# A change to a kernel

A Trainium2 kernel in raw Bass. Each change is traced through the code before it is run; then its result is given, and at the end why.

## The inputs

From the reference program:

~~~python
D_MODEL = 1024
BATCH = 1
SEQ = 512
DEPTH = 1
DEC_BATCH = 1
DEC_SEQ = 64
PAST_LEN = 512
CHUNK = 64
N_META = 16
RET_HEADS = 4
RET_DK = 64
RET_DV = 128
SWA_HEADS = 8
SWA_KV_HEADS = 2
SWA_HD = 64
WINDOW = 128
ROPE_THETA = 10000.0
N_GROUPS = 4
EXPERTS_PER_GROUP = 8
N_EXPERTS = N_GROUPS * EXPERTS_PER_GROUP
TOP_K_IN_GROUP = 2
EXPERT_FF = 256
EPS = 1e-6
NEG_INF = -1e30
RET_Q = RET_HEADS * RET_DK
RET_V = RET_HEADS * RET_DV
SWA_Q = SWA_HEADS * SWA_HD
SWA_KV = SWA_KV_HEADS * SWA_HD
MIX_WIDTH = RET_V + SWA_Q
IN_WIDTH = 2 * RET_Q + 2 * RET_V + SWA_Q + 2 * SWA_KV
SPLIT_POINTS = (RET_Q, 2 * RET_Q, 2 * RET_Q + RET_V, 2 * RET_Q + 2 * RET_V,
                2 * RET_Q + 2 * RET_V + SWA_Q, 2 * RET_Q + 2 * RET_V + SWA_Q + SWA_KV)
kernel_name = "hymba_retention_swa_hmoe_stream_step"
_drawn_inputs = setup_inputs
def setup_inputs(seed: int = 0) -> dict:
    key = jax.random.key(seed)
    ks = jax.random.split(key, 20)
    def nrm(k, shape, scale):
        return jax.random.normal(k, shape, jnp.float32) * scale
    return {
        "x_prompt": nrm(ks[0], (BATCH, SEQ, D_MODEL), 1.0),
        "x_sample": nrm(ks[1], (DEC_BATCH, DEC_SEQ, D_MODEL), 1.0),
        "cache_ret_state": nrm(ks[2], (DEPTH, DEC_BATCH, RET_HEADS, RET_DK, RET_DV), 0.1),
        "cache_swa_k": nrm(ks[3], (DEPTH, DEC_BATCH, WINDOW, SWA_KV_HEADS, SWA_HD), 1.0),
        "cache_swa_v": nrm(ks[4], (DEPTH, DEC_BATCH, WINDOW, SWA_KV_HEADS, SWA_HD), 1.0),
        "meta_tokens": nrm(ks[5], (N_META, D_MODEL), 1.0),
        "norm1_g": 1.0 + nrm(ks[6], (DEPTH, D_MODEL), 0.01),
        "w_in": nrm(ks[7], (DEPTH, D_MODEL, IN_WIDTH), D_MODEL ** -0.5),
        "q_norm_g": 1.0 + nrm(ks[8], (DEPTH, SWA_HD), 0.01),
        "k_norm_g": 1.0 + nrm(ks[9], (DEPTH, SWA_HD), 0.01),
        "ret_norm_g": 1.0 + nrm(ks[10], (DEPTH, RET_V), 0.01),
        "attn_sinks": nrm(ks[11], (DEPTH, SWA_HEADS), 0.5),
        "w_out": nrm(ks[12], (DEPTH, MIX_WIDTH, D_MODEL), MIX_WIDTH ** -0.5),
        "norm2_g": 1.0 + nrm(ks[13], (DEPTH, D_MODEL), 0.01),
        "w_group": nrm(ks[14], (DEPTH, D_MODEL, N_GROUPS), D_MODEL ** -0.5),
        "w_expert": nrm(ks[15], (DEPTH, D_MODEL, N_EXPERTS), D_MODEL ** -0.5),
        "w_gate": nrm(ks[16], (DEPTH, N_EXPERTS, D_MODEL, EXPERT_FF), D_MODEL ** -0.5),
        "w_up": nrm(ks[17], (DEPTH, N_EXPERTS, D_MODEL, EXPERT_FF), D_MODEL ** -0.5),
        "w_down": nrm(ks[18], (DEPTH, N_EXPERTS, EXPERT_FF, D_MODEL), EXPERT_FF ** -0.5),
    }
def setup_inputs(seed=0):
    import zlib
    import numpy as np
    out = dict(_drawn_inputs(seed))
    spreads = {}
    factors = {'norm1_g': 3.028,
     'q_norm_g': 8.0,
     'k_norm_g': 5.223,
     'ret_norm_g': 2.754,
     'attn_sinks': 8.0,
     'norm2_g': 3.124}
    for name, (base, spread) in spreads.items():
        noise = np.random.default_rng([zlib.crc32(name.encode()), seed]).standard_normal(out[name].shape)
        drawn = base * np.exp(spread * noise) if base else spread * noise
        out[name] = __import__('jax').numpy.asarray(drawn.astype(out[name].dtype))
    for name, factor in factors.items():
        out[name] = (out[name] * factor).astype(out[name].dtype)
    return out
~~~

## The kernel

This version passes the check below. Parts that the changes do not touch are left out, as marked.

~~~python
from contextlib import ExitStack
import numpy as np
import concourse.bass as bass
from concourse import mybir
ALU = mybir.AluOpType
ACT = mybir.ActivationFunctionType
F32 = mybir.dt.float32
F32R = mybir.dt.float32r
I32 = mybir.dt.int32
AX_X = mybir.AxisListType.X
P = 128
D = 1024
KD = D // P
SEQ, DEC, NMETA = 512, 64, 16
T_TOK = SEQ + DEC
T_ALL = T_TOK + NMETA
NT = 5
TAIL = 4
# ... lines 19 to 21 left out
QH, HD = 8, 64
# ... lines 23 to 26 left out
NG, EPG = 4, 8
NE = NG * EPG
NPAIR = NE // 2
FF = 256
CAP = 64
LEVELS = T_TOK // CAP
PER_LEVEL = 17
EPS = 1e-6
NEG = -1e30
OFF = 64.0
C_RQK, C_RV, C_RG, C_SQ, C_SKV = 0, 512, 1024, 1536, 2048
CHUNKS = [(C_SKV, 256), (C_SQ, 512), (C_RQK, 512), (C_RV, 512), (C_RG, 512)]
SKV, SQ, RQK, RV, RG = range(5)
RING = 4
OUT_K = [4, 5, 6, 7, 0, 1, 2, 3]
ORDER = [TAIL, 0, 1, 2, 3]
UNITS = [(t, g, hh) for t in ORDER for g in range(2) for hh in range(2)]
RUNITS = [(t, par) for t in ORDER for par in range(2)]
OUT0 = len(CHUNKS)
def plan():
    slots = KD * (len(CHUNKS) + 2)
    before = [[] for _ in range(slots)]
# ... lines 49 to 61 stand in the diff
    for n in range(len(UNITS)):
        s = u0 + n
        before[s + 1].append(("norm", n))
        before[s + 2].insert(0, ("pT", n))
        after[s + 2].append(("value", n))
        after[s].append(("score", n))
    for i, t in enumerate(ORDER):
        after[KD * RG + i].append(("rT", t))
    for par in range(2):
        after[KD * RG + NT + par].append(("meta_state", par))
    tail = [[] for _ in range(len(RUNITS) + 3)]
    for m, (t, par) in enumerate(RUNITS):
        if m > 1:
            tail[m].append(("rn", m - 2))
        if m:
            tail[m].append(("ro", m - 1))
        tail[m].append(("ra", m))
        if m > 1:
            tail[m].append(("rm", m - 2))
    n = len(RUNITS)
    tail[n] += [("rn", n - 2), ("ro", n - 1), ("rm", n - 2)]
    tail[n + 1] += [("rn", n - 1), ("rm", n - 1)]
    lone = KD * OUT0 + 4
    first = lone - 2
    for s in range(first, lone):
        after[s] += tail[s - first]
    tail[-1].append(("states_out",))
    for t in range(NT):
        s = KD * (OUT0 + 1) + t
        after[s].append(("square", 0, t))
        after[s].append(("hT", 0, t))
        after[s + 1].append(("logit", 0, t))
    order = []
    for s in range(slots):
        if s == lone:
            for x in tail[lone - first:]:
                order += x
        order += before[s] + [("piece", s // KD, s % KD)] + after[s]
    for t in range(NT):
        order += [("evict", OUT0 + 1, t), ("square", 1, t), ("hT", 1, t)]
        if t:
            order.append(("logit", 1, t - 1))
    order.append(("logit", 1, NT - 1))
    free, held, steps = [0, 1, 2], {}, []
    last = {"kT": "kT", "qT": "qT", "rT": "rT", "meta_state": "meta_state", "score": "value", "ra": "rm",
            "hT": "logit"}
    unit = {"score": "u", "norm": "u", "pT": "u", "value": "u", "ra": "r", "ro": "r", "rn": "r", "rm": "r"}
    for x in order:
# ... lines 110 to 113 left out
        steps.append(x + (bank,))
        if kind in last.values() and key in held:
            free.append(held.pop(key))
    return steps
def rows_of(t):
    return P if t < TAIL else DEC + NMETA
def out_rows(t):
    return P if t < TAIL else DEC
def constants():
    p = np.arange(P)
    at, cols = {}, []
    def put(name, a):
# ... lines 126 to 128 left out
        cols.append(a)
# ... lines 130 to 139 left out
    half = HD // 2
# ... lines 141 to 146 left out
    step = np.stack([p, np.where(p < DEC, p, p - DEC)], 0)[..., None] + 1.0
# ... lines 148 to 153 left out
    put("token", np.where(tok < T_TOK, tok, 0))
    put("expert_row0", np.tile(np.arange(NE) * CAP, (P, 1)))
    put("pair_row0", np.tile(np.arange(NE) % 2 * CAP, (P, 1)))
    return np.ascontiguousarray(np.concatenate(cols, 1)), at
def root_steps(eng, step, x, tmp):
    u, y, a = tmp[:, 0], tmp[:, 1], tmp[:, 2]
    step(eng.tensor_scalar(y.bitcast(I32), x.bitcast(I32), -0.5, float(0x5F1FFFF9), ALU.mult, ALU.add))
    step(eng.tensor_tensor(a, y, y, ALU.mult))
    step(eng.tensor_tensor(a, a, x, ALU.mult))
    step(eng.tensor_scalar(a, a, -0.703952253, 0.703952253 * 2.38924456, ALU.mult, ALU.add))
# ... lines 164 to 166 left out
    step(eng.tensor_scalar(a, u, 0.375, -1.25, ALU.mult, ALU.add))
    step(eng.tensor_tensor(a, a, u, ALU.mult))
    step(eng.tensor_scalar(a, a, 1.875, None, ALU.add))
    step(eng.tensor_tensor(y, a, y, ALU.mult))
    return y
def stream_step(nc, consts, x_prompt, x_sample, cache_ret_state, cache_swa_k, cache_swa_v,
# ... lines 173 to 178 left out
    hn_d = nc.dram_tensor("hn_d", [T_TOK, D], F32, kind="Internal").ap()
    y_d = nc.dram_tensor("y_d", [LEVELS * NE * CAP, D], F32, kind="Internal").ap()
# ... lines 181 to 186 left out
    with ExitStack() as ctx:
        def sb(name, shape, dt=F32):
            return ctx.enter_context(nc.sbuf_tensor(name, shape, dt))
# ... lines 190 to 204 left out
        qk_g = sb("qk_g", [P, 2, HD])
        sinks = sb("sinks", [P, QH])
        w_router = sb("w_router", [P, KD, NG + NE])
        small = sb("small", [P, 160])
# ... lines 209 to 217 stand in the diff
        ssq = sb("ssq", [P, 8])
        attn = ExitStack()
        def sba(name, shape, dt=F32):
            return attn.enter_context(nc.sbuf_tensor(name, shape, dt))
        state_p = sba("state_p", [P, 2, RDV])
        state_s = sba("state_s", [P, 2, RDV])
        rope_g = sba("rope_g", [P, 2, 2, NT, HD])
        rqk = sba("rqk", [P, NT, 512])
        rv = sba("rv", [P, NT, 512])
        gate = sba("gate", [P, NT, 512])
        sk = sba("sk", [P, NT, P])
        sv = sba("sv", [P, NT, P])
        rT = sba("rT", [P, 4, T_ALL])
# ... lines 231 to 239 left out
        h_sq = squares[:, :, :].rearrange("p a n -> p (a n)")[:, 0:512]
# ... lines 241 to 246 left out
        mix_lo = sba("mix_lo", [P, 4, T_ALL], F32R)
        with nc.sbuf_tensor("sq", [P, NT, 4, 2, HD], F32) as sq:
            pass
        mix_hi = sba("mix_hi", [P, NT * 512], F32R)[:, 0:4 * T_ALL].rearrange("p (j n) -> p j n", j=4)
        xT_hi = sba("xT_hi", [P, KD, T_ALL], F32R)
        xT_lo = sba("xT_lo", [P, KD, T_ALL], F32R)
        w_raw = sba("w_raw", [P, RING, 512])
        w_hi = sba("w_hi", [P, RING, 512], F32R)
        w_lo = sba("w_lo", [P, RING, 512], F32R)
# ... lines 256 to 258 left out
        xg = rows
        y_sb = sb("y_sb", [P, 2, D])
        xgT = sb("xgT", [P, 2, KD, P])
        glu = sb("glu", [P, 3, FF])
# ... lines 263 to 271 stand in the diff
        r32 = sb("r32", [P, NT, NG, EPG])
# ... lines 273 to 279 stand in the diff
        row_k = sb("row_k", [P, 2 * NT])
        row_l = sb("row_l", [P, 2 * NT])
        lvl_a = sb("lvl_a", [P, 2 * NT])
        lvl_b = sb("lvl_b", [P, 2 * NT])
# ... lines 284 to 302 left out
        raw_in = [sem(f"raw_in{s}") for s in range(RING)]
        hi_done = sem("hi_done")
        split = sem("split")
        piece_used = sem("piece_used")
# ... lines 307 to 313 left out
        acc_free = sem("acc_free")
# ... lines 315 to 320 left out
        raw_sq = sem("raw_sq")
        raw_sq_used = sem("raw_sq_used")
        posted = sem("posted")
        k_ps = sem("k_ps")
        q_ps = sem("q_ps")
        r_ps = sem("r_ps")
        mix_clear = sem("mix_clear")
# ... lines 328 to 409 left out
        kv_out = sem("kv_out")
        STEPS = plan()
        nth = {}
# ... lines 413 to 421 left out
        def _(sp):
# ... lines 423 to 430 left out
            def load_piece(src, width, i, s, first):
                if not first:
                    sp.wait_ge(split, i - RING + 1)
                sp.dma_start(w_raw[:, s, 0:width], src).then_inc(raw_in[s], 16)
            for c, (col, width) in enumerate(CHUNKS):
                if c == 0:
                    for k in range(KD):
                        load_piece(w_in_v[:, k, col:col + width], width, k, k % RING, k < RING)
                    continue
                with sp.Fori(0, KD // RING) as r:
                    for s in range(RING):
                        k = r * RING + s
                        load_piece(w_in_v[:, bass.ds(k, 1), col:col + width].rearrange("p o n -> p (o n)"),
                                   width, k + KD * c, s, False)
            for n in range(2):
                for j, k in enumerate(OUT_K):
                    load_piece(w_out_v[:, k, n * 512:n * 512 + 512], 512, KD * (len(CHUNKS) + n) + j,
                               j % RING, False)
# ... lines 449 to 452 left out
            sp.wait_ge(kv_out, 16 * 6)
            sp.wait_ge(st_out, 16 * 4)
            def load_pair(p, u, first):
                if not first:
                    sp.wait_ge(gu_ps, p - 1)
                for e in range(2):
                    for m, v in enumerate((gate_v, up_v)):
                        sp.dma_start(w_moe[:, u, e, m, :], v[bass.ds(p * 2 + e, 1)].rearrange("o p n -> p (o n)")
                                     ).then_inc(gu_in[u], 16)
                if not first:
# ... lines 463 to 468 left out
            with sp.Fori(1, NPAIR // 2) as i:
# ... lines 470 to 472 left out
            n_most = sp.value_load(most_i[0:1, 0:1], min_val=0, max_val=T_TOK)
            with sp.If(n_most > CAP):
                sp.wait_ge(y_ps, NPAIR)
                with sp.Fori(1, LEVELS) as lv:
                    with sp.Fori(0, NPAIR) as p:
                        it = (lv - 1) * NPAIR + p
                        sp.wait_ge(L_y, it + 1)
                        for e in range(2):
                            for m, v in enumerate((gate_v, up_v, down_v)):
# ... lines 482 to 494 left out
        def _(pool):
            rt = w_router[:, :, :]
            def alone():
                pool.sem_inc(pool_pass, 1)
            pool.dma_start(g2_both[:, :, :], norm2_g).then_inc(g_in, 16)
            pool.dma_start(retgT[:, :], ret_norm_g).then_inc(g_in, 16)
            pool.dma_start(qk_g[:, 0, :], q_norm_g.to_broadcast([P, HD])).then_inc(g_in, 16)
# ... lines 502 to 521 stand in the diff
                steps[0] += 1
                pool.wait_ge(root_step, steps[0])
            for m, b in [x[1:] for x in STEPS if x[0] == "ro"]:
                R = out_rows(RUNITS[m][0])
                pool.wait_ge(ms_ready, m + 1)
                root_steps(nc.gpsimd, step, ms_r[0:R, b, :], root_r[0:R, b])
# ... lines 528 to 534 stand in the diff
                    alone()
                nc.gpsimd.tensor_copy(idx_now[:, u, :], idx[:, bass.ds(p, 1)]).then_inc(idx_c, 1)
                pool.wait_ge(idx_c, p + 1)
                if not first:
                    alone()
# ... lines 540 to 547 left out
            with pool.Fori(1, NPAIR // 2) as i:
# ... lines 549 to 551 left out
            n_most = pool.value_load(most_i[0:1, 0:1], min_val=0, max_val=T_TOK)
            with pool.If(n_most > CAP):
                pool.wait_ge(xg_ps, NPAIR)
                with pool.Fori(1, LEVELS) as lv:
                    pool.wait_ge(L_idx, lv)
                    alone()
                    with pool.Fori(0, NPAIR) as p:
                        it = (lv - 1) * NPAIR + p
                        pool.wait_ge(L_xt, it + 1)
                        alone()
                        nc.gpsimd.tensor_copy(idx_now[:, 0, :], idx[:, bass.ds(p, 1)]).then_inc(L_col, 1)
                        pool.wait_ge(L_col, it + 1)
                        alone()
# ... lines 565 to 567 left out
            def fetch(levels):
                for t in range(NT):
                    for k in range(2):
                        n = out_rows(t)
                        pool.indirect_dma_start(out=y_tok[0:n, t, k, :], out_offset=None,
                                                in_=y_d[0:levels * NE * CAP, :],
# ... lines 574 to 585 left out
        def _(pe):
# ... lines 587 to 593 left out
            for t in range(NT):
                pe.wait_ge(x_in[t], 16 if t < TAIL else 32)
                R = rows_of(t)
# ... lines 597 to 608 left out
            def piece(c, kk, b):
                n = KD * c + kk
                s = n % RING
                pe.wait_ge(split, n + 1)
                width = CHUNKS[c][1] if c < OUT0 else 512
                if c < OUT0:
                    a_hi, a_lo = xT_hi[:, kk, :], xT_lo[:, kk, :]
                elif kk < 4:
                    a_hi, a_lo = mix_hi[:, kk, :], mix_lo[:, kk, :]
                    if c == OUT0:
                        pe.wait_ge(mix_clear, 1)
                        pe.wait_ge(o_hi, len(UNITS) - 3 + kk)
                        pe.wait_ge(o_lo, len(UNITS) - 3 + kk)
                else:
                    a_hi, a_lo = xT_hi[:, kk - 4, :], xT_lo[:, kk - 4, :]
                    if c == OUT0 and kk == 4:
                        pe.wait_ge(rm_hi, len(RUNITS))
                        pe.wait_ge(rm_lo, len(RUNITS))
                for t in range(NT):
                    R = rows_of(t)
                    if kk == 0 and c > 0:
                        pe.wait_ge(acc_free, nth["evict", c - 1, t])
                    for j, (a, w) in enumerate(((a_hi, w_hi), (a_hi, w_lo), (a_lo, w_hi))):
                        l = mm(acc[0:R, t, 0:width], a[:, P * t:P * t + R], w[:, s, 0:width],
                               start=(kk == 0 and j == 0), stop=(kk == KD - 1 and j == 2))
                    if kk == KD - 1:
                        l.then_inc(acc_done, 1)
                    elif t == NT - 1:
                        l.then_inc(piece_used, 1)
                if kk == KD - 1:
                    pe.wait_ge(acc_done, NT * (c + 1))
                    pe.sem_inc(piece_used, 1)
            def kT(t, b):
                R = rows_of(t)
                take(b)
                pe.wait_ge(posted, nth["post", SKV, t])
# ... lines 645 to 650 left out
            def qT(t, b):
                R = rows_of(t)
                take(b)
                pe.wait_ge(posted, nth["post", SQ, t])
# ... lines 655 to 657 left out
                l.then_inc(q_ps, 1)
                busy[b] = [(qT_ev, nth["qT", t])]
            def rT_(t, b):
                R = rows_of(t)
                take(b)
                pe.wait_ge(posted, nth["post", RQK, t])
# ... lines 664 to 668 left out
            def score(i, b):
                t, g, hh = UNITS[i]
                take(b)
                pe.wait_ge(qT_ev, nth["qT", t])
# ... lines 673 to 729 left out
            def meta_state(par, b):
                take(b)
                pe.wait_ge(acc_free, nth["evict", RV, TAIL])
                pe.wait_ge(posted, nth["post", RQK, TAIL])
                outer(DEC, NMETA, TAIL, par, b)
                busy[b] = [(st_new, st_nth["meta_state", par])]
            def ret_scores(m, b):
# ... lines 737 to 740 left out
                pe.wait_ge(rT_ev, nth["rT", t])
# ... lines 742 to 776 left out
            def hid_T(n, t, b):
                R = out_rows(t)
                take(b)
                pe.wait_ge(acc_free, nth["evict", OUT0 + n, t])
# ... lines 781 to 785 left out
            def logit(n, t, b):
                R = out_rows(t)
                pe.wait_ge(hT_ev, nth["hT", n, t])
# ... lines 789 to 793 left out
            does = {"piece": piece, "kT": kT, "qT": qT, "rT": rT_, "score": score, "pT": probs_T,
# ... lines 795 to 842 left out
            def first_half(p, u, rnd, first):
                if not first:
                    pe.wait_ge(xg_ev, p)
                rows_T(p, u, rnd * 16 + 16).then_inc(xg_ps, 1)
                pe.wait_ge(xg_ev, p + 1)
                pe.wait_ge(gu_in[u], rnd * 64 + 64)
                gate_up(u, u, u).then_inc(gu_ps, 1)
            def second_half(p, u, rnd, first):
# ... lines 851 to 853 left out
                pe.wait_ge(dn_in[u], rnd * 32 + 32)
                if not first:
# ... lines 856 to 858 left out
            pe.wait_ge(acc_free, NT * (OUT0 + 2))
# ... lines 860 to 862 left out
            with pe.Fori(1, NPAIR // 2) as i:
# ... lines 864 to 869 left out
            n_most = pe.value_load(most_i[0:1, 0:1], min_val=0, max_val=T_TOK)
            with pe.If(n_most > CAP):
                pe.wait_ge(y_ev, NPAIR)
                pe.sem_inc(L_xt, 1)
                pe.sem_inc(L_y, 1)
                with pe.Fori(1, LEVELS) as lv:
                    pe.wait_ge(L_oh, lv)
                    find_rows().then_inc(L_ips, 1)
                    with pe.Fori(0, NPAIR) as p:
# ... lines 879 to 890 left out
        def _(act):
            af = nc.scalar.activation
            steps = [0]
            def step(ins):
                ins.then_inc(act_step, 1)
                steps[0] += 1
                act.wait_ge(act_step, steps[0])
            squared = [0]
# ... lines 899 to 906 left out
            for t in range(NT):
                R = rows_of(t)
# ... lines 909 to 913 left out
                step(af(rqk[0:R, 0:2, :].rearrange("p a n -> p (a n)"), x_sb[0:R, t, :], ACT.Square,
                        accum_out=ssq[0:R, t:t + 1]))
                for half in range(2):
                    n += 1
                    act.wait_ge(xt_part, n)
                    nc.scalar.copy(xT_hi[:, 4 * half:4 * half + 4, P * t:P * t + R],
                                   part[:, half, :, 0:R]).then_inc(xt_hi, 1)
            act.wait_ge(rstd_ready, 1)
            def evict(c, t, b):
                if c >= OUT0:
                    return
                R = rows_of(t)
                r1 = rstd1[0:R, t:t + 1]
                act.wait_ge(acc_done, NT * c + t + 1)
                if c == SKV:
                    af(sk[0:R, t, :], acc[0:R, t, 0:P], ACT.Copy, scale=r1)
                    af(sv[0:R, t, :], acc[0:R, t, P:2 * P], ACT.Copy, scale=r1).then_inc(acc_free, 1)
                    return
# ... lines 932 to 952 stand in the diff
                act.dma_start(v_shift[64:128, :, :], sv[0:64, 0:4, :]).then_inc(shift_in, 16)
                act.dma_start(v_shift[0:64, 1:4, :], sv[64:128, 0:3, :]).then_inc(shift_in, 16)
                act.dma_start(own[0:64, :, 0, :], sv[0:64, 0:4, :]).then_inc(shift_in, 16)
                act.dma_start(own[0:64, :, 1, :], sv[64:128, 0:4, :]).then_inc(shift_in, 16)
            def keys_out(b):
                act.wait_ge(posted, NT)
                for out_p, out_s, rows_, old in ((k_prompt, k_sample, sk, ck), (v_prompt, v_sample, sv, cv)):
                    op = out_p.rearrange("o b w g d -> (o b w) (g d)")
                    os = out_s.rearrange("o b w g d -> (o b w) (g d)")
                    act.dma_start(op, rows_[:, 3, :]).then_inc(kv_out, 16)
                    act.dma_start(os[DEC:, :], rows_[0:DEC, TAIL, :]).then_inc(kv_out, 16)
                    act.dma_start(os[0:WINDOW - DEC, :], old[DEC:, :]).then_inc(kv_out, 16)
            def kT(t, b):
                R = rows_of(t)
                act.wait_ge(k_ps, nth["kT", t])
                if t == TAIL:
                    nc.scalar.copy(skT[:, CACHE0:CACHE0 + P], side[:, b, P:2 * P])
                nc.scalar.copy(skT[:, P * t:P * t + R], side[:, b, 0:R]).then_inc(kT_ev, 1)
            def rT_(t, b):
                R = rows_of(t)
                act.wait_ge(r_ps, nth["rT", t])
                nc.scalar.copy(rT[:, :, P * t:P * t + R],
                               side[:, b, :].rearrange("p (j n) -> p j n", j=4)[:, :, 0:R]).then_inc(rT_ev, 1)
            def score(i, b):
                R = out_rows(UNITS[i][0])
                act.wait_ge(s_max, i + 1)
                for hl in range(2):
                    af(probs[0:R, b, hl, :], side[0:R, b, 256 * hl:256 * hl + KEYS], ACT.Exp,
                       scale=HD ** -0.5, bias=soft[0:R, b, 2 + hl:3 + hl], accum_out=soft[0:R, b, 4 + hl:5 + hl])
                af(soft[0:R, b, 8:10], soft[0:R, b, 6:8], ACT.Exp).then_inc(s_exp, 1)
            def probs_T(i, b):
                R = out_rows(UNITS[i][0])
                act.wait_ge(pT_ps, i + 1)
                nc.scalar.copy(probsT[:, b, 0, :, 0:R],
                               side[:, b, 0:2 * P].rearrange("p (j n) -> p j n", j=2)[:, :, 0:R])
                nc.scalar.copy(probsT[0:CH + NMETA, b, 1, :, 0:R],
                               side[0:CH + NMETA, b, 2 * P:].rearrange("p (j n) -> p j n", j=2)[:, :, 0:R]
                               ).then_inc(pT_ev, 1)
            def value(i, b):
# ... lines 992 to 994 left out
                if i == 0:
                    act.wait_ge(mix_clear, 1)
                nc.scalar.copy(mix_hi[:, 2 * g + hh, P * t:P * t + R], side[:, b, 0:R]).then_inc(o_hi, 1)
            def ret_out(m, b):
                R = out_rows(RUNITS[m][0])
                act.wait_ge(ro_ps, m + 1)
                af(squares[0:R, b, :], side[0:R, b, 2 * P:], ACT.Square).then_inc(ro_sq, 1)
            def ret_T(m, b):
# ... lines 1003 to 1005 left out
                nc.scalar.copy(xT_hi[:, par:4:2, P * t:P * t + R], part_r[:, b, :, 0:R]).then_inc(rm_hi, 1)
# ... lines 1007 to 1012 left out
            def square(n, t, b):
                R = out_rows(t)
                act.wait_ge(acc_free, nth["evict", OUT0 + n, t])
                act.wait_ge(ssq_clear, 2)
                if nth["square", n, t] > 1:
# ... lines 1018 to 1024 stand in the diff
                if kind in does:
                    does[kind](*args)
            act.wait_ge(rstd2_rdy, 1)
            for t in range(NT):
# ... lines 1029 to 1032 left out
                af(rows[0:R, b, :], x_sb[0:R, t, :], ACT.Copy, scale=rstd2[0:R, t:t + 1]).then_inc(hn_rows, 1)
# ... lines 1034 to 1036 left out
            step(af(r4b[:, :, :], r4[:, :, :], ACT.Exp))
            act.sem_inc(r_expd, 1)
            act.wait_ge(r_exp, 2)
            af(small[:, 20:25], small[:, 25:30], ACT.Exp).then_inc(r_expd, 1)
            def pair_out(p, u, rnd, first):
                act.wait_ge(y_ps, p + 1)
                if not first:
                    act.wait_ge(y_out[u], rnd * 16)
                step_free(nc.scalar.copy(y_sb[:, u, :], acc[:, 2:4, :].rearrange("p b n -> p (b n)")), p)
# ... lines 1046 to 1050 left out
            def pair_exp(p, u, first):
                act.wait_ge(gu_ps, p + 1)
                if not first:
                    act.wait_ge(e_act, p)
                af(glu[:, 0, :], acc[:, u, 0:FF], ACT.Exp, scale=-1.0).then_inc(e_exp, 1)
# ... lines 1056 to 1061 left out
            with act.Fori(1, NPAIR // 2 - 1) as i:
# ... lines 1063 to 1068 left out
            n_most = act.value_load(most_i[0:1, 0:1], min_val=0, max_val=T_TOK)
            with act.If(n_most > CAP):
                act.wait_ge(y_out[0], 8 * NPAIR)
                act.sem_inc(L_ye, 1)
                act.sem_inc(L_out, 16)
                with act.Fori(1, LEVELS) as lv:
                    with act.Fori(0, NPAIR) as p:
                        it = (lv - 1) * NPAIR + p
                        act.wait_ge(L_gu, it + 1)
                        af(glu[:, 0, :], acc[:, 0, 0:FF], ACT.Exp, scale=-1.0).then_inc(L_ex, 1)
                        act.wait_ge(L_y, it + 2)
                        act.wait_ge(L_out, it * 16 + 16)
                        nc.scalar.copy(y_sb[:, 0, :], acc[:, 2:4, :].rearrange("p b n -> p (b n)")).then_inc(L_ye, 1)
# ... lines 1082 to 1085 left out
        def _(dve):
            tt = nc.vector.tensor_tensor
            ts = nc.vector.tensor_scalar
            stt = nc.vector.scalar_tensor_tensor
            red = nc.vector.tensor_reduce
            steps = [0]
            def step(ins):
                ins.then_inc(dve_step, 1)
                steps[0] += 1
                dve.wait_ge(dve_step, steps[0])
            def inv_root(n, R=P):
# ... lines 1097 to 1102 stand in the diff
            n = 0
            for t in range(NT):
                R = rows_of(t)
                for half in range(2):
# ... lines 1107 to 1120 left out
            step(ts(ms[:, 0:NT], ssq[:, 0:NT], 1.0 / D, EPS, ALU.mult, ALU.add))
            step(nc.vector.tensor_copy(rstd1[:, :], inv_root(NT)))
            dve.sem_inc(rstd_ready, 1)
            dve.wait_ge(g_in, 16 * 6)
            for a in range(2):
                g = qk_g[:, a:a + 1, :].to_broadcast([P, NT, HD])
                step(tt(rope_g[:, a, 0], cos_t, g, ALU.mult))
                h = HD // 2
# ... lines 1129 to 1132 left out
            def rope(src, nh, R, cos, sin):
                h = HD // 2
                s = src.rearrange("p (n d) -> p n d", n=nh)
                a = h_a[0:R, 0:nh * HD].rearrange("p (n d) -> p n d", n=nh)
                b = h_b[0:R, 0:nh * HD].rearrange("p (n d) -> p n d", n=nh)
                step(tt(a, s, cos.unsqueeze(1).to_broadcast([R, nh, HD]), ALU.mult))
                step(tt(b[:, :, 0:h], s[:, :, h:], sin[:, 0:h].unsqueeze(1).to_broadcast([R, nh, h]), ALU.mult))
                step(tt(b[:, :, h:], s[:, :, 0:h], sin[:, h:].unsqueeze(1).to_broadcast([R, nh, h]), ALU.mult))
# ... lines 1141 to 1148 stand in the diff
                    dve.wait_ge(raw_sq, squared[0])
                    step(ts(h_a[0:R, :], h_sq[0:R, :], 1.0, None, ALU.add))
                    dve.sem_inc(raw_sq_used, 1)
                    step(nc.vector.reciprocal(h_b[0:R, :], h_a[0:R, :]))
                    tt(gate[0:R, t, :], gate[0:R, t, :], h_b[0:R, :], ALU.mult).then_inc(posted, 1)
                    return
                if c == RQK:
                    raw = rqk[0:R, t, :]
                    a = rope(raw, 8, R, cos_t[0:R, t], sin_t[0:R, t])
                    tt(raw.rearrange("p (n d) -> p n d", n=8), a,
                       ret_scale[0:R, t // TAIL, :].unsqueeze(2).to_broadcast([R, 8, HD]), ALU.mult
# ... lines 1160 to 1173 stand in the diff
                    tt(raw.rearrange("p (n d) -> p n d", n=2), a, r, ALU.mult).then_inc(posted, 1)
                    return
                for g in range(2):
                    l = tt(sq[0:R, t, :, g, :], a[:, 4 * g:4 * g + 4, :],
                           factor[:, 4 * g:4 * g + 4].unsqueeze(2).to_broadcast([R, 4, HD]), ALU.mult)
                l.then_inc(posted, 1)
            def meta_v(b):
                dve.wait_ge(acc_free, NT)
# ... lines 1182 to 1184 left out
            def qT(t, b):
                R = rows_of(t)
                dve.wait_ge(q_ps, nth["qT", t])
                nc.vector.tensor_copy(sqT[:, :, P * t:P * t + R],
                                      side[:, b, :].rearrange("p (j n) -> p j n", j=4)[:, :, 0:R]
                                      ).then_inc(qT_ev, 1)
            def score(i, b):
                t, g, hh = UNITS[i]
                R = out_rows(t)
                if i == 0:
                    dve.wait_ge(q_ps, NT)
                    nc.vector.memset(mix_hi[:, :, T_TOK:].bitcast(F32), 0.0)
                    nc.vector.memset(mix_lo[:, :, T_TOK:].bitcast(F32), 0.0).then_inc(mix_clear, 1)
                dve.wait_ge(s_ps, i + 1)
                s2 = side[:, b, :].rearrange("p (h n) -> p h n", h=2)
                if t == 0:
                    nc.vector.memset(s2[0:64, :, 0:WINDOW], NEG)
                    step(nc.vector.memset(s2[64:128, :, 0:CH], NEG))
                sink = sinks[0:R, 4 * g + 2 * hh:4 * g + 2 * hh + 2]
                v = soft[0:R, b, :]
                step(red(v[:, 0:2], s2[0:R, :, 0:KEYS], AX_X, ALU.max))
                step(stt(out=v[:, 0:2], in0=v[:, 0:2], scalar=HD ** -0.5, in1=sink, op0=ALU.mult, op1=ALU.max))
                ts(v[:, 2:4], v[:, 0:2], -1.0, None, ALU.mult)
                tt(v[:, 6:8], sink, v[:, 0:2], ALU.subtract).then_inc(s_max, 1)
            def norm(i, b):
# ... lines 1210 to 1212 left out
                step(tt(v[:, 10:12], v[:, 4:6], v[:, 8:10], ALU.add))
                step(nc.vector.reciprocal(v[:, 12:14], v[:, 10:12]))
                tt(probs[0:R, b], probs[0:R, b], v[:, 12:14].unsqueeze(2).to_broadcast([R, 2, KEYS]), ALU.mult
                   ).then_inc(s_prob, 1)
            def value(i, b):
                t, g, hh = UNITS[i]
                R = out_rows(t)
                dve.wait_ge(o_hi, i + 1)
                tok = slice(P * t, P * t + R)
                tt(mix_lo[:, 2 * g + hh, tok], side[:, b, 0:R], mix_hi[:, 2 * g + hh, tok].bitcast(F32),
                   ALU.subtract).then_inc(o_lo, 1)
            def ps_state(par, b):
                return side[64 * par:64 * par + 64, b, 0:2 * P].rearrange("p (i v) -> p i v", i=2)
            def meta_state(par, b):
# ... lines 1227 to 1236 left out
            def ret_out(m, b):
# ... lines 1238 to 1244 left out
                step(tt(tmp, ps_state(par, b), state[hs], ALU.add))
                tt(state[hs], tmp, decay[hs, t // TAIL, :].unsqueeze(2).to_broadcast([64, 2, RDV]), ALU.mult
                   ).then_inc(st_new, 1)
                step(red(ssq[0:R, 0:2], squares[0:R, b, :].rearrange("p (j n) -> p j n", j=2), AX_X, ALU.add))
                ts(ms_r[0:R, b, :], ssq[0:R, 0:2], 1.0 / RDV, EPS, ALU.mult, ALU.add).then_inc(ms_ready, 1)
            def ret_norm(m, b):
                t, par = RUNITS[m]
                R = out_rows(t)
                dve.wait_ge(posted, nth["post", RG, t])
                a = h_a[0:R, 0:2 * P].rearrange("p (j n) -> p j n", j=2)
                g2 = gate[0:R, t, :].rearrange("p (j q n) -> p j q n", j=2, q=2)[:, :, par, :]
# ... lines 1256 to 1268 left out
            def evict(c, t, b):
                if c < OUT0:
                    return
                R = out_rows(t)
                cols = slice(512 * (c - OUT0), 512 * (c - OUT0) + 512)
                dve.wait_ge(acc_done, NT * c + t + 1)
                tt(x_sb[0:R, t, cols], x_sb[0:R, t, cols], acc[0:R, t, :], ALU.add).then_inc(acc_free, 1)
            def hid_T(n, t, b):
                R = out_rows(t)
                dve.wait_ge(hT_ps, nth["hT", n, t])
# ... lines 1279 to 1281 left out
            def logit(n, t, b):
                R = out_rows(t)
                if n == 0 and t == 0:
                    step(nc.vector.memset(logits[:, :, :], 0.0))
                dve.wait_ge(lg_ps, nth["logit", n, t])
                ps = side[0:R, b, 0:NG + NE]
                if n == 0:
# ... lines 1289 to 1295 stand in the diff
                if kind in does:
                    does[kind](*args)
            dve.wait_ge(sq2, 2 * NT)
            step(tt(ms[:, 0:NT], ssq2[:, 0, :], ssq2[:, 1, :], ALU.add))
            step(ts(ms[:, 0:NT], ms[:, 0:NT], 1.0 / D, EPS, ALU.mult, ALU.add))
            step(nc.vector.tensor_copy(rstd2[:, :], inv_root(NT)))
            dve.sem_inc(rstd2_rdy, 1)
            dve.wait_ge(lg_ev, 2 * NT)
            step(tt(logits[:, :, :], logits[:, :, :], rstd2[:, :].unsqueeze(2).to_broadcast([P, NT, NG + NE]),
# ... lines 1305 to 1309 left out
            def first_of(oh_out, vals, top, n):
                c = cand[:, :, 0:n]
                step(tt(c, vals, wide(top, n), ALU.is_equal))
                step(ts(small[:, 100:100 + n], iota[:, 0:n], -OFF, None, ALU.add))
                step(tt(c, c, small[:, 100:100 + n].unsqueeze(1).to_broadcast([P, NT, n]), ALU.mult))
                step(red(col(120), c, AX_X, ALU.min))
                step(tt(oh_out, c, wide(col(120), n), ALU.is_equal))
            step(red(col(30), gl, AX_X, ALU.max))
            step(tt(r4[:, :, :], gl, wide(col(30), NG), ALU.subtract))
            dve.sem_inc(r_exp, 1)
            first_of(oh_g[:, :, :], gl, col(30), NG)
            e4 = logits[:, :, NG:].rearrange("p t (g e) -> p t g e", g=NG)
            for t in range(NT):
                step(tt(r32[:, t], e4[:, t], oh_g[:, t, :].unsqueeze(2).to_broadcast([P, NG, EPG]), ALU.mult))
            step(red(el[:, :, :], r32[:, :, :, :].rearrange("p t g e -> p t e g"), AX_X, ALU.add))
            step(red(col(35), el[:, :, :], AX_X, ALU.max))
            first_of(oh_e[:, 0], el[:, :, :], col(35), EPG)
            step(stt(out=el2[:, :, :], in0=oh_e[:, 0], scalar=NEG, in1=el[:, :, :], op0=ALU.mult, op1=ALU.add))
            step(red(col(40), el2[:, :, :], AX_X, ALU.max))
            first_of(oh_e[:, 1], el2[:, :, :], col(40), EPG)
            step(tt(col(25), col(40), col(35), ALU.subtract))
            dve.sem_inc(r_exp, 1)
            for k in range(2):
                for g in range(NG):
                    step(tt(oh[:, k, :, EPG * g:EPG * g + EPG], oh_e[:, k],
                            wide(oh_g[:, :, g], EPG), ALU.mult))
            step(tt(chosen[:, :, :], oh[:, 0], oh[:, 1], ALU.add))
            step(nc.vector.memset(chosen[DEC:, TAIL, :], 0.0))
            dve.sem_inc(m_ready, 1)
            dve.wait_ge(r_expd, 2)
            step(red(col(50), r4b[:, :, :], AX_X, ALU.add))
            step(ts(col(55), col(20), 1.0, None, ALU.add))
# ... lines 1342 to 1344 left out
            for k in range(2):
                for t in range(NT):
                    o2 = oh[:, k, t, :].rearrange("p (a b) -> p a b", b=2)
                    j = k * NT + t
                    step(tt(pair_tok[:, j, :], o2[:, :, 0], o2[:, :, 1], ALU.add))
                    step(ts(pair_tok[:, j, :], pair_tok[:, j, :], const("token")[:, t:t + 1], None, ALU.mult))
            dve.wait_ge(rank_ps, 1)
            step(nc.vector.tensor_copy(rank[:, :, :], side3[:, 0:NE * NT].rearrange("p (t e) -> p t e", t=NT)))
            step(red(most[:, :], side3[:, NE * NT:NE * NT + NE], AX_X, ALU.max))
            step(nc.vector.tensor_copy(most_i[:, :], most[:, :]))
            e_row = const("expert_row0").unsqueeze(1).to_broadcast([P, NT, NE])
            p_row = const("pair_row0").unsqueeze(1).to_broadcast([P, NT, NE])
            def pick(dst, values):
                for k in range(2):
                    step(tt(tmp_k[:, k], oh[:, k], values, ALU.mult))
                step(red(dst, tmp_k[:, :, :, :].rearrange("p k t e -> p (k t) e"), AX_X, ALU.add))
            pick(rank_k[:, :], rank[:, :, :])
# ... lines 1362 to 1364 left out
            step(ts(slot_i[:, :], slot_i[:, :], CAP.bit_length() - 1, None, ALU.logical_shift_right))
            step(nc.vector.tensor_copy(lvl_a[:, :], slot_i[:, :]))
            step(tt(slot_f[:, :], slot_f[:, :], rank_k[:, :], ALU.add))
            step(stt(out=slot_f[:, :], in0=lvl_a[:, :], scalar=float((NE - 1) * CAP), in1=slot_f[:, :],
                     op0=ALU.mult, op1=ALU.add))
            step(nc.vector.tensor_copy(slot_i[:, :], slot_f[:, :]))
            step(tt(row_k[:, :], row_k[:, :], rank_k[:, :], ALU.add))
            step(nc.vector.memset(level0[:, :], 0.0))
            def rows_of_level(one):
                one(ts(lvl_a[:, :], rank_k[:, :], level0[:, 0:1], None, ALU.subtract))
                one(ts(lvl_b[:, :], lvl_a[:, :], float(CAP), 1000.0, ALU.is_ge, ALU.mult))
                one(ts(lvl_a[:, :], lvl_a[:, :], 0.0, 1000.0, ALU.is_lt, ALU.mult))
                one(tt(lvl_a[:, :], lvl_a[:, :], lvl_b[:, :], ALU.add))
                one(tt(lvl_a[:, :], lvl_a[:, :], row_k[:, :], ALU.add))
                one(ts(row_l[:, :], lvl_a[:, :], level0[:, 0:1], None, ALU.subtract))
# ... lines 1380 to 1382 left out
            dve.sem_inc(oh_ready, 1)
            dve.wait_ge(idx_ps, 1)
            step(nc.vector.tensor_copy(idx[:, :], side3[:, 256:256 + NPAIR]))
            dve.sem_inc(slots_ready, 1)
            dve.sem_inc(idx_ready, 1)
# ... lines 1388 to 1393 left out
            def glu_steps(u, wait):
                ts(glu[:, 1, :], glu[:, 0, :], 1.0, None, ALU.add).then_inc(glu_step, 1)
# ... lines 1396 to 1426 left out
            with dve.If(n_most > CAP):
                with dve.Fori(1, LEVELS) as lv:
# ... lines 1429 to 1436 left out
                    dve.sem_inc(L_oh, 1)
# ... lines 1438 to 1450 left out
            for t in range(NT):
# ... lines 1452 to 1456 left out
                dve.sem_inc(y_fin, 1)
# ... lines 1458 to 1462 left out
def kernel(**inputs):
# ... lines 1464 to 1470 left out
    args.append(nc.dram_tensor("in_consts_dram", table.shape, _mybir.dt.float32, kind="ExternalInput").ap())
    for name in _INS:
# ... lines 1473 to 1481 left out
        args.append(nc.dram_tensor(f"in_{name}_dram", a.shape, _mybir.dt.from_np(a.dtype), kind="ExternalInput").ap())
    for i, shape in enumerate(_OUTS):
        args.append(nc.dram_tensor(f"out_{i}_dram", shape, _mybir.dt.float32, kind="ExternalOutput").ap())
# ... lines 1485 to 1487 left out
~~~

## The check

Each version is built for the chip and then run in the instruction-level simulator with its race detector on. The run must end, and the outputs must be finite and agree with the reference within bounds. A version can fail by a data race, a semaphore race, a deadlock, NaN or inf, wrong values, a read of memory that it has not written, or a refusal by the build. The simulator fills memory that was never written with NaN and refuses most reads of bytes that still belong to an earlier tile.

## Change 1, to the kernel above

~~~diff
--- before.py
+++ after.py
@@ -49,13 +49,16 @@
     after = [[] for _ in range(slots)]
     for c in range(len(CHUNKS) + 1):
         after[KD * c + KD - 1] += [("evict", c, t) for t in range(NT)]
+    for c in (SKV, SQ):
+        after[KD * c + KD] += [("sums", c, t) for t in range(NT)] + [("root", c)]
     for i, t in enumerate(ORDER):
-        after[KD * SQ + i].append(("post", SKV, t))
-        after[KD * SQ + i + 1].append(("kT", t))
-        after[KD * RQK + i].append(("post", SQ, t))
-        after[KD * RQK + i + 1].append(("qT", t))
+        after[KD * SQ + i + 1].append(("post", SKV, t))
+        after[KD * RQK + i + 1].append(("post", SQ, t))
         after[KD * RV + i].append(("post", RQK, t))
         after[KD * OUT0 + i // 2].append(("post", RG, t))
+    for i, t in enumerate(ORDER):
+        after[KD * SQ + i + 3].append(("kT", t))
+        after[KD * RQK + i + 3].append(("qT", t))
     after[KD * SQ - 1].append(("meta_v",))
     after[KD * RQK - 1].append(("kv_out",))
     u0 = KD * RQK + 4
@@ -209,9 +212,10 @@
         soft = sb("soft", [P, 3, 16])
         ssq2 = sb("ssq2", [P, 2, NT])
         rstd2 = sb("rstd2", [P, NT])
-        ms = sb("ms", [P, 8])
-        xsq = sb("xsq", [P, 512])
-        root = sb("root", [P, 3, 8])
+        ms = sb("ms", [P, NT * QH])
+        root = sb("root", [P, 3, NT * QH])
+        ssq_qk = sb("ssq_qk", [P, NT * QH])
+        rstd_qk = sb("rstd_qk", [P, NT * QH])
         ms_r = sb("ms_r", [P, 3, 2])
         root_r = sb("root_r", [P, 3, 3, 2])
         rstd1 = sb("rstd1", [P, NT])
@@ -263,9 +267,11 @@
         actv = sb("actv", [P, FF])
         actT = sb("actT", [P, 2, P])
         chosen = sb("chosen", [P, NT, NE])
-        rank = sb("rank", [P, NT, NE])
+        oh_e = sb("oh_e", [P, 2, NT, EPG])
         hnT = sb("hnT", [P, 3, 4, P])
         logits = sb("logits", [P, NT, NG + NE])
+        xsq = sb("xsq", [P, 512])
+        rank = sb("rank", [P, NT, NE])
         r4 = sb("r4", [P, NT, NG])
         r4b = sb("r4b", [P, NT, NG])
         oh_g = sb("oh_g", [P, NT, NG])
@@ -273,7 +279,6 @@
         el = sb("el", [P, NT, EPG])
         el2 = sb("el2", [P, NT, EPG])
         cand = sb("cand", [P, NT, EPG])
-        oh_e = sb("oh_e", [P, 2, NT, EPG])
         oh = sb("oh", [P, 2, NT, NE])
         tmp_k = sb("tmp_k", [P, 2, NT, NE])
         rank_k = sb("rank_k", [P, 2 * NT])
@@ -502,20 +507,15 @@
             pool.dma_start(qk_g[:, 1, :], k_norm_g.to_broadcast([P, HD])).then_inc(g_in, 16)
             pool.dma_start(sinks[:, :], attn_sinks.to_broadcast([P, QH])).then_inc(g_in, 16)
             pool.dma_start(w_router[:, :, :], w_group).then_inc(g_in, 16)
-            def split_piece(i, s, rnd, width, first):
-                pool.wait_ge(raw_in[s], (rnd + 1) * 16)
-                if not first:
-                    pool.wait_ge(piece_used, i - RING + 1)
-                    alone()
-                nc.gpsimd.tensor_copy(w_hi[:, s, 0:width], w_raw[:, s, 0:width]).then_inc(hi_done, 1)
+            def split_piece(i, s, width):
                 pool.wait_ge(hi_done, i + 1)
                 nc.gpsimd.tensor_tensor(w_lo[:, s, 0:width], w_raw[:, s, 0:width],
                                         w_hi[:, s, 0:width].bitcast(F32), ALU.subtract).then_inc(split, 1)
             for k in range(KD):
-                split_piece(k, k % RING, k // RING, CHUNKS[0][1], k < RING)
+                split_piece(k, k % RING, CHUNKS[0][1])
             with pool.Fori(2, 2 * OUT0 + 2) as r:
                 for s in range(RING):
-                    split_piece(r * RING + s, s, r, 512, False)
+                    split_piece(r * RING + s, s, 512)
             steps = [0]
             def step(ins):
                 ins.then_inc(root_step, 1)
@@ -528,7 +528,7 @@
                 pool.sem_inc(root_ready, 1)
             with pool.Fori(2 * OUT0 + 2, 2 * (OUT0 + 2)) as r:
                 for s in range(RING):
-                    split_piece(r * RING + s, s, r, 512, False)
+                    split_piece(r * RING + s, s, 512)
             def gather(p, u, first):
                 if not first:
                     pool.wait_ge(xg_ps, p - 1)
@@ -932,21 +932,35 @@
                 dst = {SQ: sq[0:R, t].rearrange("p h g d -> p (h g d)"), RQK: rqk[0:R, t, :],
                        RV: rv[0:R, t, :], RG: gate[0:R, t, :]}[c]
                 af(dst, acc[0:R, t, :], ACT.Copy, scale=r1).then_inc(acc_free, 1)
-            def post(c, t, b):
+            def squares_of(c, t, b):
                 R = rows_of(t)
                 act.wait_ge(acc_free, nth["evict", c, t])
-                if c == RQK:
-                    return
                 if squared[0]:
                     act.wait_ge(raw_sq_used, squared[0])
                 squared[0] += 1
-                if c == RG:
-                    af(h_sq[0:R, :], gate[0:R, t, :], ACT.Exp, scale=-1.0).then_inc(raw_sq, 1)
-                elif c == SKV:
+                if c == SKV:
                     af(h_sq[0:R, 0:P], sk[0:R, t, :], ACT.Square).then_inc(raw_sq, 1)
                 else:
                     af(h_sq[0:R, :], sq[0:R, t].rearrange("p h g d -> p (h g d)"), ACT.Square
                        ).then_inc(raw_sq, 1)
+            def post(c, t, b):
+                if c != RG:
+                    return
+                R = rows_of(t)
+                act.wait_ge(acc_free, nth["evict", c, t])
+                act.wait_ge(raw_sq_used, squared[0])
+                squared[0] += 1
+                af(h_sq[0:R, :], gate[0:R, t, :], ACT.Exp, scale=-1.0).then_inc(raw_sq, 1)
+            def high(n):
+                if n >= KD * (OUT0 + 2):
+                    return
+                s, width = n % RING, CHUNKS[0][1] if n < KD else 512
+                act.wait_ge(raw_in[s], 16 * (n // RING + 1))
+                if n >= RING:
+                    act.wait_ge(piece_used, n - RING + 1)
+                nc.scalar.copy(w_hi[:, s, 0:width], w_raw[:, s, 0:width]).then_inc(hi_done, 1)
+            def piece(c, kk, b):
+                high(KD * c + kk + RING - 1)
             def meta_v(b):
                 act.wait_ge(acc_free, NT)
                 own = v_own[:, :, :].rearrange("p (t c) d -> p t c d", c=2)
@@ -1018,7 +1032,10 @@
                     act.wait_ge(sq2, nth["square", n, t] - 1)
                 af(xsq[0:R, :], x_sb[0:R, t, 512 * n:512 * n + 512], ACT.Square,
                    accum_out=ssq2[0:R, n, t:t + 1]).then_inc(sq2, 1)
-            does = {"evict": evict, "post": post, "meta_v": meta_v, "kv_out": keys_out, "kT": kT, "rT": rT_,
+            for n in range(RING - 1):
+                high(n)
+            does = {"piece": piece, "evict": evict, "sums": squares_of, "post": post, "meta_v": meta_v,
+                    "kv_out": keys_out, "kT": kT, "rT": rT_,
                     "score": score, "pT": probs_T, "value": value, "ro": ret_out, "rm": ret_T,
                     "states_out": states_out, "square": square}
             for kind, *args in STEPS:
@@ -1097,6 +1114,7 @@
                 return root_steps(nc.vector, step, ms[0:R, 0:n], root[0:R, :, 0:n])
             step(nc.vector.memset(ssq[:, :], 1.0))
             dve.sem_inc(ssq_clear, 1)
+            step(nc.vector.memset(ssq_qk[:, :], 1.0))
             step(nc.vector.memset(ssq2[:, :, :], 1.0))
             dve.sem_inc(ssq_clear, 1)
             dve.wait_ge(c_in, 32)
@@ -1141,8 +1159,23 @@
                 step(tt(a, a, b, ALU.add))
                 return a
             squared = [0]
+            def sums(c, t, b):
+                R, nh = rows_of(t), 2 if c == SKV else QH
+                squared[0] += 1
+                dve.wait_ge(raw_sq, squared[0])
+                step(red(ssq_qk[0:R, nh * t:nh * t + nh],
+                         h_sq[0:R, 0:nh * HD].rearrange("p (n d) -> p n d", n=nh), AX_X, ALU.add))
+                dve.sem_inc(raw_sq_used, 1)
+            def factors(c, b):
+                n = NT * (2 if c == SKV else QH)
+                step(ts(ms[:, 0:n], ssq_qk[:, 0:n], 1.0 / HD, EPS, ALU.mult, ALU.add))
+                step(nc.vector.tensor_copy(rstd_qk[:, 0:n], inv_root(n)))
+            posts = [0]
             def post(c, t, b):
                 R = rows_of(t)
+                if posts[0]:
+                    dve.wait_ge(posted, posts[0])
+                posts[0] += 1
                 dve.wait_ge(acc_free, nth["evict", c, t])
                 if c == RG:
                     squared[0] += 1
@@ -1160,14 +1193,8 @@
                        ).then_inc(posted, 1)
                     return
                 nh, kind = (2, 1) if c == SKV else (QH, 0)
-                w = nh * HD
-                squared[0] += 1
-                dve.wait_ge(raw_sq, squared[0])
-                step(red(ssq[0:R, 0:nh], h_sq[0:R, 0:w].rearrange("p (n d) -> p n d", n=nh), AX_X, ALU.add))
-                dve.sem_inc(raw_sq_used, 1)
-                step(ts(ms[0:R, 0:nh], ssq[0:R, 0:nh], 1.0 / HD, EPS, ALU.mult, ALU.add))
+                factor = rstd_qk[0:R, nh * t:nh * t + nh]
                 raw = sk[0:R, t, :] if c == SKV else sq[0:R, t].rearrange("p h g d -> p (h g d)")
-                factor = inv_root(nh, R)
                 a = rope(raw, nh, R, rope_g[0:R, kind, 0, t], rope_g[0:R, kind, 1, t])
                 if c == SKV:
                     r = factor.unsqueeze(2).to_broadcast([R, nh, HD])
@@ -1289,7 +1316,7 @@
                     nc.vector.tensor_copy(logits[0:R, t, :], ps).then_inc(lg_ev, 1)
                 else:
                     tt(logits[0:R, t, :], logits[0:R, t, :], ps, ALU.add).then_inc(lg_ev, 1)
-            does = {"evict": evict, "post": post, "meta_v": meta_v, "qT": qT, "score": score, "norm": norm,
+            does = {"evict": evict, "sums": sums, "root": factors, "post": post, "meta_v": meta_v, "qT": qT, "score": score, "norm": norm,
                     "value": value, "meta_state": meta_state, "ra": ret_scores, "ro": ret_out,
                     "rn": ret_norm, "rm": ret_T, "hT": hid_T, "logit": logit}
             for kind, *args in STEPS:
~~~

### Trace

1. The diff, in its order.
- `plan()`: adds `sums` and `root` for SKV and SQ at slot KD*c+KD. Posts of SKV and SQ move one slot later, and `kT` and `qT` move to i+3.
- SBUF: `ms` and `root` grow to 40 columns. `ssq_qk` and `rstd_qk` are new. `xsq`, `rank` and `oh_e` change place in the allocation order.
- Pool: `split_piece` loses the copy to `w_hi` and its waits on `raw_in` and `piece_used`.
- Act: gains `squares_of`, `high` and `piece`, and `post` keeps only RG.
- Vector: gains a memset of `ssq_qk`, `sums`, `factors` and a wait on `posted` before each post. The per-tile root is gone.
- Both `does` tables gain `sums`; Act's also gains `piece`, and Vector's `root`.

2. Slot numbers. KD = 8, SKV = 0, SQ = 1, RQK = 2.
- Evict SKV is at slot 7. Its sums and root are at slot 8, its posts at 9 to 13, `kT` at 11 to 15.
- Evict SQ is at slot 15. Its sums and root are at 16, its posts at `KD * RQK + i + 1` = 17, 18, 19, 20, 21.
- `qT` is at `KD * RQK + i + 3` = 19, 20, 21, 22, 23.
- The unchanged `u0 = KD * RQK + 4` gives 20, so score n is at slot 20 + n, norm n before piece 21 + n, and pT n before piece 22 + n.

3. Does the weight split still order its buffers?
- Act issues `high(0)` to `high(2)`, then `high(n + 3)` at piece n.
- `high(3)` waits `raw_in[3]` >= 16. `high(4)`, issued at piece 1, waits `raw_in[0]` >= 32 and `piece_used` >= 1. A middle trip, n = 30 issued at piece 27, waits `raw_in[2]` >= 128 and `piece_used` >= 27. The last, n = 55 issued at piece 52, waits `raw_in[3]` >= 224 and `piece_used` >= 52. Pieces 53 to 55 return at once.
- The load of n waits `split` >= n - 3, which the Pool gives for piece n - 4, and that piece needs nothing newer.
- The Pool waits only `hi_done` >= i + 1, yet `high(i)` had already met both `raw_in` and `piece_used`, so the write of `w_lo` is ordered behind the last matmul that read the slot.
- The Pool covers 0 to 7, 8 to 47 and 48 to 55, which is 56 pieces. The chain holds.

4. Does `high` block Act against an evict? At piece 7 Act runs `high(10)`, which needs `piece_used` >= 7. Pieces 0 to 6 give that without any evict. Piece 8 on the PE waits `acc_free`, which Act gives right after `high(10)`. No cycle.

5. Sums and root of SKV.
- Act's Square number k + 1 waits `raw_sq_used` >= k. Vector's `sums` waits `raw_sq` and increments `raw_sq_used` after a completed reduction.
- The columns are 2t to 2t + 1, ten in all. Rows 80 to 127 of the tail keep 1.0 from the memset, so the full-height root reads written bytes.
- For SQ the columns are 8t to 8t + 7, forty in all, and `ms` and `root` now have 40. Columns 32 to 39 in rows 80 to 127 still hold 1.0.
- `keys_out` at slot 15 waits `posted` >= 5, and the SKV posts end at slot 13. Good.

6. Do the banks suffice? At slot 22 scores 0 and 1 hold two banks and `qT` takes the third and returns it. `value` 0 then frees one before score 2. At slot 23 scores 1 and 2 hold two. The pool of three never runs dry in the printed order.

7. Who waits on all the `qT` transposes? Vector's `score` has, at i == 0, `dve.wait_ge(q_ps, NT)` before clearing `mix_hi`. The storage of `mix_hi` starts where `sq` was released, so the wait guards PE reads of `sq`. NT is 5, and each PE `qT` gives one increment through `l.then_inc(q_ps, 1)`. Can five arrive while Vector stands in score 0?
- In the old plan the SQ posts were at 16 to 20 and `qT` at 17 to 21. At slot 20 the fifth post precedes score 0 in the list, and the PE's fifth `qT` at slot 21 comes before pT 0 at slot 22. That worked.
- In the new plan Vector's slot 20 is: post SQ for i = 3, `qT` for i = 1, score 0. The post for i = 4 (t = 3) is at slot 21, behind score 0 on the same in-order stream.

8. Following the PE from there.
- Slot 19: `qT` i = 0, `q_ps` = 1. Slot 20: `qT` i = 1, `q_ps` = 2, then score 0.
- Slot 21: piece 21, `qT` i = 2 with its post from slot 19, `q_ps` = 3, then score 1.
- Slot 22 starts with pT 0, which needs the probabilities that Vector's `norm` 0 signals by `s_prob`. The body of pT is left out, but the next part does not depend on it.
- Even past that, `qT` i = 4 at slot 23 has `pe.wait_ge(posted, nth["post", SQ, t])`, the tenth post. Vector issues that post only after score 0 returns.
- So Vector waits for `q_ps` = 5, the fifth increment waits for `posted` = 10, and `posted` stands at 9. The ring is closed with printed lines only.

9. Could anything else lift `q_ps` or move that post? No other increment of `q_ps` is printed. The list order comes from `order += before[s] + [("piece", ...)] + after[s]`, with slot 21 after slot 20, and PE, Act and Vector each walk `STEPS` in that order. Step 7 therefore stands on every schedule.

10. Remaining places.
- The added `dve.wait_ge(posted, posts[0])` waits only for the previous post's own last instruction, so it closes.
- The growth of `ms`, `root`, `ssq_qk` and `rstd_qk` is 128 + 384 + 160 + 160 = 832 bytes per partition, and the full total cannot be formed from the printed lines.
- `xsq` moves after the attention region's allocations. It is first written by `square` at slot KD * 6 = 48, far beyond slot 20, so any overlap there is met later.
- `rank` and `oh_e` are used in the router, later still.

11. Weighing. The weight split, the sums, the roots and the banks hold. The one certain fault is that post SQ for i = 4 was put at slot 21 and its `qT` at slot 23, while Vector's score 0 at slot 20 still demands all five transposes. No race or wrong value is seen earlier. The forecast is a hang in score 0, with Vector on `q_ps` >= 5 and the PE stopped by slot 22 or 23.

Verdict before the run: it deadlocks (chance of passing: 3 in 100).

### Result

The version deadlocked.

~~~text
DeadlockException: Deadlock detected!
simulate(): machine quiescent with 55 timeline(s) still parked — deadlock:
  core 0 I-1419: parked on SemWait { wait: SyncWait { sync_type: semaphore, id: 146, ant_name: Some("s_prob"), wait_mode: sem_ge_imm, wait_value: Some(1), wait_reg: None }, receive_overhead_ns: 29 }
  core 0 I-1437: parked on DeviceAcq
~~~

## Trying a fix

Steps 7 to 9 found the reported fault: I-1419 waits for `s_prob` >= 1, the signal of `norm` 0, which stands behind Vector's score 0. With `u0` and the `q_ps` wait in score 0 left as they are, the SQ posts must end by slot 20 and their `qT` by slot 21. A second wait of this kind lies further on. The Pool's first loop ends with i = 47 and `hi_done` >= 48, before its `ro` roots. Act issues `high(47)` only at piece 44, behind the retention tail inserted at `lone` = 44. That tail likely needs `root_ready`, whose wait is left out, so Act and Pool would block each other. Ending the first Pool loop at i = 43 frees the roots, because pieces 44 onward come after the tail.

~~~diff
--- before.py
+++ after.py
@@ -54,10 +54,10 @@
     for i, t in enumerate(ORDER):
         after[KD * SQ + i + 1].append(("post", SKV, t))
-        after[KD * RQK + i + 1].append(("post", SQ, t))
+        after[KD * RQK + i].append(("post", SQ, t))
         after[KD * RV + i].append(("post", RQK, t))
         after[KD * OUT0 + i // 2].append(("post", RG, t))
     for i, t in enumerate(ORDER):
         after[KD * SQ + i + 3].append(("kT", t))
-        after[KD * RQK + i + 3].append(("qT", t))
+        after[KD * RQK + i + 1].append(("qT", t))
     after[KD * SQ - 1].append(("meta_v",))
     after[KD * RQK - 1].append(("kv_out",))
@@ -514,5 +514,5 @@
             for k in range(KD):
                 split_piece(k, k % RING, CHUNKS[0][1])
-            with pool.Fori(2, 2 * OUT0 + 2) as r:
+            with pool.Fori(2, 2 * OUT0 + 1) as r:
                 for s in range(RING):
                     split_piece(r * RING + s, s, 512)
@@ -527,5 +527,5 @@
                 root_steps(nc.gpsimd, step, ms_r[0:R, b, :], root_r[0:R, b])
                 pool.sem_inc(root_ready, 1)
-            with pool.Fori(2 * OUT0 + 2, 2 * (OUT0 + 2)) as r:
+            with pool.Fori(2 * OUT0 + 1, 2 * (OUT0 + 2)) as r:
                 for s in range(RING):
                     split_piece(r * RING + s, s, 512)
~~~

Sums and root are appended to slot 16 before post SQ 0, so the factors stay ready. The fifth post at slot 20 precedes score 0, and the fifth `qT` at slot 21 precedes pT 0. The Pool covers 8 to 43, the roots, then 44 to 55, which still makes 56 pieces. The main risk is the moved `xsq`, `oh_e` and `rank`, whose overlap with attention buffers rests on unprinted lines. A pass is more likely than not. Chance of passing: 77 in 100.

The patched version passed the check.

The patched version passed, so the reported ring is gone. It was not run on a chip. The patch cures the fault and gives up the later slots for the SQ posts and their `qT`. The Pool loop edit was not run alone, so the second hang stays unproven; `root_ready` there was a guess at a left-out wait.

## Why change 1 failed

The deciding rule comes from the code: PE, Act and Vector each walk `STEPS` in order, so a step that waits for a full count needs every producer of that count to be reachable without it. Before the change the last SQ post was listed ahead of score 0.

The Pool's split loops lie outside `STEPS`. Before the change the Pool copied piece 47 to `w_hi` itself and needed of the PE only `piece_used` >= 44, which piece 43 gives before most of the retention tail. The change tied that split to a step of Act behind the tail. If the tail waits for the Pool's roots, the first loop has to end with pieces whose `high` Act issues before the tail.

A chip would hang in the first ring too, since these are the program's own semaphores.

The trace in hindsight. The forecast was right. Steps 7 to 9 decided it; the message settles PE at slot 22, in pT 0, and the left-out pT wait that step 8 set aside.

Step 3 is very likely false at "The chain holds.", and with it step 11 at "The weight split, the sums, the roots and the banks hold". The Pool had to split pieces 44 to 47 before its roots, and for the last of them `hi_done` >= 48, which Act gives only after the retention tail. That tail likely needs the Pool's roots, as the `root_ready` wait is left out. No run showed this second hang; the patched version avoids it by moving pieces 44 to 47 into the Pool's second loop.

To carry over. When producer and consumer steps are shifted in a shared schedule, recompute the slot of every unshifted step that waits for the full count. When a copy moves to an engine that issues it some pieces ahead, compare its last issue point with whatever the old engine does between its loops.
